# A change to a kernel

A Trainium2 kernel in Tile for eight cores. Each change is traced through the code before it is run; then its result is given, and at the end why.

## The inputs

From the reference program:

~~~python
D_MODEL = 1024
BATCH = 1
SEQ = 2048
DEPTH = 1
D_INNER = 2 * D_MODEL
GLA_WIDTH = D_INNER // 2
MLSTM_WIDTH = D_INNER - GLA_WIDTH
GLA_HEADS = 4
GLA_KEY_WIDTH = GLA_WIDTH // 2
GLA_DK = GLA_KEY_WIDTH // GLA_HEADS
GLA_DV = GLA_WIDTH // GLA_HEADS
GLA_GATE_RANK = 16
GLA_GATE_TAU = 16.0
MLSTM_HEADS = 4
MLSTM_DH = MLSTM_WIDTH // MLSTM_HEADS
QKV_BLOCK = 4
QKV_NBLOCKS = MLSTM_WIDTH // QKV_BLOCK
CONV_WIDTH = 4
CHUNK = 64
EPS = 1e-6
SPLIT_SIZES = (GLA_KEY_WIDTH, GLA_KEY_WIDTH, GLA_WIDTH, GLA_WIDTH, GLA_GATE_RANK, MLSTM_WIDTH, MLSTM_WIDTH)
PROJ_WIDTH = sum(SPLIT_SIZES)
kernel_name = "hymba_style_gla_mlstm_hybrid"
_first_inputs = setup_float32
_narrow_inputs = setup_float32
~~~

The reference program's inputs, by name, type and shape, before any split over the cores:

~~~text
x: bfloat16 [1, 2048, 1024]
norm_g: bfloat16 [1024]
w_in: bfloat16 [1024, 5136]
w_gla_gate_up: bfloat16 [16, 512]
b_gla_gate: bfloat16 [512]
gla_norm_g: bfloat16 [4, 256]
conv_w: bfloat16 [4, 1024]
conv_b: bfloat16 [1024]
w_q_m: bfloat16 [256, 4, 4]
w_k_m: bfloat16 [256, 4, 4]
w_v_m: bfloat16 [256, 4, 4]
w_igate: bfloat16 [3072, 4]
b_igate: bfloat16 [4]
w_fgate: bfloat16 [3072, 4]
b_fgate: bfloat16 [4]
mlstm_norm_g: bfloat16 [4, 256]
mlstm_skip: bfloat16 [1024]
w_out: bfloat16 [2048, 1024]
final_norm_g: bfloat16 [1024]
~~~

## The kernel

This version passes the check below. Parts that the changes do not touch are left out, as marked.

~~~python
import contextlib
import numpy as np
import concourse.bass as bass
import concourse.tile as tile
from concourse import mybir
from concourse.libnrt import (
    PhysicalAddress,
    get_dma_mask_from_physical,
    logical_to_physical_core_id,
)
BF = mybir.dt.bfloat16
F32 = mybir.dt.float32
I32 = mybir.dt.int32
ACT = mybir.ActivationFunctionType
OP = mybir.AluOpType
POOL = mybir.EngineType.Pool
GROUPS = [list(range(8))]
T = 1024
NT = 8
EPS = 1e-6
# ... lines 21 to 43 left out
def kernel(tc: tile.TileContext, ins: dict, outs: list) -> None:
# ... lines 45 to 55 left out
    with st:
        P = st.enter_context(tc.sbuf_pool(name="persist", bufs=1))
        W = st.enter_context(tc.sbuf_pool(name="work", bufs=2))
        J = st.enter_context(tc.sbuf_pool(name="junkp", bufs=1))
        F4 = st.enter_context(tc.sbuf_pool(name="f4", bufs=4))
        T2 = st.enter_context(tc.sbuf_pool(name="t2", bufs=6))
# ... lines 62 to 65 left out
        def bank(dt=F32):
            return PA.tile([128, 512 if dt == F32 else 1024], dt, tag="bank", name="bank")
        def fill(dt=F32):
            return PB.tile([128, 512 if dt == F32 else 1024], dt, tag="fill", name="fill")
# ... lines 70 to 72 left out
        xp = [X4.tile([128, 2, 1024], BF, tag="x4", name=f"x{i}") for i in range(4)]
        uT = P.tile([128, 8, T], BF, name="uT")
        wbuf = P.tile([128, 8192], BF, name="wbuf")
        yrecv = [wbuf[:].rearrange("p (r d) -> p r d", r=8), uT[:]]
        cc = st.enter_context(
            tc.collective(
                replica_groups=GROUPS,
                shared_outs=[grecv[:], recvS[:]] + [o[:] for o in orecv] + [wbuf[:], uT[:]],
# ... lines 81 to 84 left out
        sy.dma_start(out=xp[0][:, 0:1, :], in_=xv[:, 0:1, :])
        sy.dma_start(out=xp[0][:, 1:2, :], in_=xv[:, 1:2, :])
        sy.dma_start(out=xp[1][:], in_=xv[:, 2:4, :])
        ident = P.tile([128, 256], F32, name="ident")
        s.dma_start(out=ident[:], in_=common_d[:, 0:256])
        vecb = P.tile([128, 25], BF, name="vecb")
        s.dma_start(out=vecb[:, 0:8], in_=ins["norm_g"][:].rearrange("(t p) -> p t", p=128))
        halo = T2.tile([3, 1024], BF, tag="t2", name="halo")
# ... lines 93 to 95 left out
        def wload(wt, off, n):
            sy.dma_start(out=wt, in_=w_in[:, bass.ds(off, n)].rearrange("(k p) n -> p k n", p=128))
        wxm = P.tile([128, 8, 256], BF, name="wxm")
        wload(wxm[:], 3088 + h * 256, 256)
        sy.dma_start(out=xp[2][:], in_=xv[:, 4:6, :])
        sy.dma_start(out=xp[3][:], in_=xv[:, 6:8, :])
        ctab = P.tile([128, common_np.shape[1] - 256], F32, name="ctab_s")
        sy.dma_start(out=ctab[:], in_=common_d[:, 256:])
        for t in range(2):
            g.dma_start(out=vecb[:, 8 + t * 4 : 12 + t * 4],
                        in_=ins["conv_w"][:, bass.ds(h * 256 + t * 128, 128)].rearrange("k p -> p k"))
        g.dma_start(out=vecb[:, 16:18], in_=ins["conv_b"][bass.ds(h * 256, 256)].rearrange("(t p) -> p t", p=128))
# ... lines 108 to 122 left out
        for off, n, src in [
# ... lines 124 to 127 left out
        ]:
            g.dma_start(out=vecb[:, off : off + n], in_=src)
        bg = P.tile([128, 2], BF, name="bg")
        for gi, nm in enumerate(("b_igate", "b_fgate")):
            g.dma_start(out=bg[:, gi : gi + 1], in_=ins[nm][bass.ds(h, 1)].partition_broadcast(128))
        wup = P.tile([16, 128], BF, name="wup")
        g.dma_start(out=wup[:], in_=ins["w_gla_gate_up"][:, bass.ds(h * 128, 128)])
        wvr = wbuf[:, 0:2176].rearrange("p (k n) -> p k n", k=8)
        wk = wbuf[:, 2176:3200].rearrange("p (k n) -> p k n", k=8)
        wzg = wbuf[:, 3200:5248].rearrange("p (k n) -> p k n", k=8)
        wzm = wbuf[:, 5248:7296].rearrange("p (k n) -> p k n", k=8)
        v.memset(wbuf[:, 7296:8192], 0.0)
# ... lines 140 to 149 stand in the diff
        def load_wouts():
            for q in range(4):
                sy.dma_start(out=wouts[:, q * 4 : q * 4 + 4, :],
                             in_=w_out[q * 512 : (q + 1) * 512, :].rearrange("(k p) n -> p k n", p=128))
        trif = ctab[:, 0:128]
        pbias = ctab[:, 128:256]
        onesf = ctab[:, 256:384]
        cmask = ctab[0:16, 384:400]
        sel7 = ctab[0:16, 400:528]
        idf = ident[:, 0:128]
        blkf = ident[:, 128:256]
        flag = htab[:, 0:1]
        idb = P.tile([128, 128], BF, name="idb")
        v.tensor_copy(out=idb[:], in_=idf)
        trii = trif.bitcast(I32)
        epsb = P.tile([128, 1], F32, name="epsb")
        v.memset(epsb[:], EPS)
        oneb = P.tile([128, 1], F32, name="oneb")
        v.memset(oneb[:], 1.0)
        zero1 = P.tile([128, 1], F32, name="zero1")
        v.memset(zero1[:], 0.0)
        lnq = P.tile([128, 1], F32, name="lnq")
        v.memset(lnq[:], -0.5 * float(np.log(128.0)))
# ... lines 173 to 184 stand in the diff
        def rms_stats(dst, src, n, t):
            junk = J.tile([128, 1024], BF, tag=f"junk{t % 2}", name="junk")
            if t % 2 == 0:
                s.activation(junk[0:n, :], src, ACT.Square, scale=1.0 / 32, accum_out=dst)
            else:
                v.scalar_tensor_tensor(out=junk[0:n, :], in0=src, scalar=1.0 / 1024, in1=src,
# ... lines 191 to 199 stand in the diff
                for k2 in range(4):
                    for t in range(2):
                        pe.transpose(tw[kk][:, k2 * 256 + t * 128 : k2 * 256 + (t + 1) * 128],
                                     xp[p][:, t, (kk * 4 + k2) * 128 : (kk * 4 + k2 + 1) * 128], idb[:])
            return tw
        def tr_ev(p, tw):
            for k2 in range(4):
                for kk in range(2):
                    k = kk * 4 + k2
                    dst = uT[:, k, p * 256 : (p + 1) * 256]
                    src = tw[kk][:, k2 * 256 : (k2 + 1) * 256]
                    if kk == 0:
# ... lines 212 to 232 stand in the diff
                pe.matmul(bk[:], wxm[:, k, t * 128 : (t + 1) * 128], uT[:, k, n * 512 : (n + 1) * 512],
# ... lines 234 to 302 stand in the diff
        for q in range(6):
            v.tensor_tensor(
                out=bd[:, q, :].rearrange("p (n e) -> p n e", e=4),
                in0=blkf.rearrange("p (n e) -> p n e", e=4),
                in1=bd4[:, q, :].unsqueeze(1).to_broadcast([128, 32, 4]), op=OP.mult)
        def conv(n, t):
            bk = bank()
            for k in range(4):
                pe.matmul(bk[:], dg[:, t, k, :], xmT[:, t, n * 512 + k : n * 512 + k + 512],
                          start=(k == 0), stop=(k == 3))
            s.activation(cT[:, t, n * 512 : (n + 1) * 512], bk[:], ACT.Silu, bias=vec[:, 16 + t : 17 + t])
        conv(0, 0)
        conv(0, 1)
        bdt_ps = fill(BF)
        for q in range(6):
            pe.transpose(bdt_ps[:, q * 128 : (q + 1) * 128], bd[:, q, :], idb[:])
        bdt = T2.tile([128, 1024], BF, tag="t2", name="bdt")
# ... lines 320 to 325 stand in the diff
        for t in range(2):
            pe.matmul(wg_ps[:, t * 8 : t * 8 + 8], bdq(t), wg4[:, :, t, 0, :], start=True, stop=False)
            pe.matmul(wg_ps[:, t * 8 : t * 8 + 8], bdq(2 + t), wg4[:, :, t, 1, :], start=False, stop=True)
            pe.matmul(wg_ps[:, 16 + t * 8 : 24 + t * 8], bdq(4 + t), wg4[:, :, t, 2, :], start=True, stop=True)
        for t in range(2):
            pe.matmul(wg_ps[:, 128 + t * 128 : 256 + t * 128], bdq(2 + t), bdq(t), start=True, stop=True)
        wgc = P.tile([128, 32], BF, name="wgc")
        v.tensor_copy(out=wgc[:], in_=wg_ps[:, 0:32])
# ... lines 334 to 343 stand in the diff
            for t in range(2):
                pe.matmul(gsl, cT[:, t, c * 128 : (c + 1) * 128], wgc[:, t * 8 : t * 8 + 8], start=(t == 0), stop=False)
            for t in range(2):
                pe.matmul(gsl, xmT[:, t, 3 + c * 128 : 3 + (c + 1) * 128], wgc[:, 16 + t * 8 : 24 + t * 8],
                          start=False, stop=(t == 1))
        gpart = P.tile([128, 4, 2, 8, 2], F32, name="gpart")
        for a in range(2):
            v.tensor_copy(out=gpart[:, :, a, :, :],
                          in_=gps[:, 0:64].rearrange("p (c q e) -> p e c q", c=8, q=2))
        inc = cc.remote_dma_broadcast_einops(
            grecv[:], gpart[:].rearrange("p e a c q -> p (e a c q)"), remote_sem=cc.sems[0],
            rearrange="R p (S q) -> S p R q", sizes={"q": 16})
        cc.wait_inc(cc.sems[0], inc, acquire=[grecv[:]])
        vm = P.tile([128, NT, 257], BF, name="vm")
        g.memset(vm[:, :, 256:257], 1.0)
        stg = J.tile([128, 8, 128], BF, tag="junk0", name="stg")
        g.memset(stg[:], 0.0)
# ... lines 361 to 367 stand in the diff
                        in_=grecv[:].rearrange("p (e a) j -> p (a j) e", a=2),
                        axis=mybir.AxisListType.X, op=OP.add)
        ia = P.tile([128, 16], F32, name="ia")
        lm = P.tile([128, 16], F32, name="lm")
        gsv = gsum[:].rearrange("p a c q -> p (a c) q")
        v.tensor_scalar(out=lm[:], in0=gsv[:, :, 1], scalar1=bg[:, 1:2], scalar2=None, op0=OP.add)
        v.tensor_scalar(out=ia[:], in0=gsv[:, :, 0], scalar1=bg[:, 0:1], scalar2=None, op0=OP.add)
        s.activation(lm[:], lm[:], ACT.Softplus, scale=-1.0)
        v.memset(wouts[:, 0:16:4, 0:1], 0.0)
        load_wouts()
        for t in range(6, 8):
            vr_ev(t, vr_mm(t))
        def vm_step(t2):
            bk = fill()
            for t in (0, 1):
                tt = t2 * 2 + t
                for c in range(2):
                    pe.matmul(bk[:, t * 256 + c * 128 : t * 256 + (c + 1) * 128],
                              xmT[:, c, 3 + tt * 128 : 3 + (tt + 1) * 128], bd[:, 4 + c, :], start=True, stop=True)
# ... lines 387 to 393 stand in the diff
        rT = T2.tile([16, T], BF, tag="t2", name="rT")
        v.tensor_copy(out=rT[:], in_=rps[0:16, :])
        vm_step(0)
        vm_step(1)
        tot = P.tile([128, 16], F32, name="tot")
        v.tensor_copy(out=tot[:], in_=bps[:, 16:32])
        inc_ = P.tile([128, 16], F32, name="inc_")
        v.tensor_tensor_scan(out=inc_[:], data0=tot[:], data1=zero1[:].to_broadcast([128, 16]), initial=0.0,
                             op0=OP.add, op1=OP.add)
        Bt = P.tile([128, 16], F32, name="Bt")
        v.tensor_tensor(out=inc_[:], in0=inc_[:], in1=tot[:], op=OP.subtract)
        v.tensor_tensor(out=Bt[:], in0=bps[:, 0:16], in1=inc_[:], op=OP.add)
        gt = P.tile([128, 16], F32, name="gt")
        v.tensor_tensor(out=gt[:], in0=ia[:], in1=Bt[:], op=OP.add)
        L = F4.tile([128, T], F32, tag="f4", name="L")
        Sp = F4.tile([128, T], F32, tag="f4", name="Sp")
        for n in range(2):
            sl = slice(n * 512, (n + 1) * 512)
            zp = bank()
            pe.matmul(zp[:], wup[:], rT[:, sl], start=True, stop=True)
# ... lines 414 to 444 stand in the diff
        v.tensor_copy(out=gT[:], in_=gtp[0:16, 0:128])
        v.tensor_tensor_scan(out=cm[:], data0=gT[:], data1=gT[:], initial=-1e30, op0=OP.max, op1=OP.max)
        dgm = P.tile([16, 16], F32, name="dgm")
        v.tensor_scalar(out=dgm[:], in0=idf[0:16, 0:16], scalar1=cm[:, 127:128], scalar2=None, op0=OP.mult)
        cps = bank()
        pe.matmul(cps[0:16, 0:16], onesf[0:16, 0:16], dgm[:], start=True, stop=True)
        F(4)
        def scan(n):
            sl = slice(n * 512, (n + 1) * 512)
            v.tensor_tensor_scan(out=Sp[:, sl], data0=L[:, sl], data1=zero1[:].to_broadcast([128, 512]),
                                 initial=0.0 if n == 0 else Sp[:, 511:512], op0=OP.add, op1=OP.add)
        off = P.tile([16, 16], F32, name="off")
        v.tensor_tensor(out=off[:], in0=cps[0:16, 0:16], in1=cmask, op=OP.add)
        om = P.tile([16, 1], F32, name="om")
        v.tensor_reduce(out=om[:], in_=off[:], axis=mybir.AxisListType.X, op=OP.max)
        Mx = P.tile([16, 128], F32, name="Mx")
        v.tensor_scalar(out=Mx[:], in0=cm[:], scalar1=om[:], scalar2=0.0, op0=OP.max, op1=OP.max)
        mtp = bank()
        pe.transpose(mtp[:, 0:16], Mx[:], idf[0:16, 0:16])
        pe.matmul(mtp[:, 16:17], sel7, Mx[:, 127:128], start=True, stop=True)
        mb = [bank(), bank()]
        for c in range(8):
# ... lines 467 to 473 stand in the diff
            s.copy(nM[:, n * 4 : n * 4 + 4, :].rearrange("p c t -> p (c t)"), mb[n][:])
        F(8)
        mt = P.tile([128, 16], F32, name="mt")
        v.tensor_tensor(out=mt[:], in0=mtp[:, 0:16], in1=Bt[:], op=OP.subtract)
        Mp = P.tile([128, 9], F32, name="Mp")
        v.tensor_scalar(out=Mp[:, 0:1], in0=mtp[:, 16:17], scalar1=flag, scalar2=None, op0=OP.mult)
        Sp3 = Sp[:].rearrange("p (c t) -> p c t", t=128)
        rf = P.tile([128, 9], F32, name="rf")
        v.tensor_copy(out=rf[:, 0:8], in_=Sp3[:, :, 63])
        v.tensor_copy(out=rf[:, 8:9], in_=Sp[:, T - 1 : T])
        eg2 = P.tile([128, 16], F32, name="eg2")
        v.tensor_tensor(out=eg2[:, 0:8], in0=rf[:, 0:8], in1=rf[:, 1:9], op=OP.subtract)
        v.tensor_scalar(out=eg2[:, 8:16], in0=rf[:, 0:8], scalar1=-1.0, scalar2=None, op0=OP.mult)
# ... lines 487 to 493 stand in the diff
        injg = eg2[:, 8:16]
        v.tensor_copy(out=Mp[:, 1:9], in_=nM[:, :, 127])
        def own(name, src):
            d = P.tile([128, 8], F32, name=name + "d")
            o = P.tile([128, 8], F32, name=name)
            v.tensor_tensor(out=d[:], in0=src[:, 8:16], in1=src[:, 0:8], op=OP.subtract)
            v.scalar_tensor_tensor(out=o[:], in0=d[:], scalar=flag, in1=src[:, 0:8], op0=OP.mult, op1=OP.add)
            return o
# ... lines 502 to 504 left out
        v.tensor_tensor(out=mex[:, 0, :], in0=gow[:], in1=Mp[:, 1:9], op=OP.subtract)
        v.tensor_tensor(out=mex[:, 1, :], in0=Mp[:, 0:8], in1=Mp[:, 1:9], op=OP.subtract)
        v.tensor_scalar(out=mex[:, 2, :], in0=mow[:], scalar1=-2.0,
                        scalar2=float(np.log(EPS)), op0=OP.mult, op1=OP.add)
        s.activation(mex[:], mex[:], ACT.Exp)
        wkx = mex[:, 0, :]
        dec = mex[:, 1, :]
        enm = mex[:, 2, :]
# ... lines 513 to 520 stand in the diff
        F(4)
        kps = bank(BF)
        for c in range(8):
            pe.transpose(kps[:, c * 128 : (c + 1) * 128], kg[:, c * 128 : (c + 1) * 128], idb[:])
        s.copy(ktk[:], kps[:])
        Q = P.tile([128, 2, 256], F32, name="Q")
        Rb = P.tile([128, 8, 256], BF, name="Rb")
        sendS = P.tile([128, 770], BF, name="sendS")
        C = P.tile([128, 2, 2, 257], F32, name="C")
        Cb = P.tile([128, 8, 2, 257], BF, name="Cb")
        def km_step(c):
            bk = bank()
            for d in range(2):
                pe.matmul(bk[:, d * 128 : (d + 1) * 128], cT[:, d, c * 128 : (c + 1) * 128], kq[:, d, :],
                          start=True, stop=True)
            km = W.tile([128, 256], BF, tag="km", name="km")
            s.activation(km[:], bk[:, 0:256], ACT.Copy, scale=wkx[:, c : c + 1])
# ... lines 538 to 544 stand in the diff
                v.scalar_tensor_tensor(out=Q[:, c % 2, :], in0=Q[:, (c - 1) % 2, :], scalar=eg[:, c - 1 : c],
                                       in1=bk[:, 0:256], op0=OP.mult, op1=OP.add)
            s.activation(Rb[:, c + 1, :] if c < 7 else sendS[:, 0:256], Q[:, c % 2, :], ACT.Copy,
                         scale=eg[:, c : c + 1])
        def ml_state(c, km):
            for d in range(2):
                bk = bank()
                pe.matmul(bk[:, 0:257], km[:, d * 128 : (d + 1) * 128], vm[:, c, :], start=True, stop=True)
                nx = (c + 1) % 2
                if c == 0:
                    v.tensor_copy(out=C[:, nx, d, :], in_=bk[:, 0:257])
                else:
                    dst = C[:, nx, d, :] if c < 7 else sendS[:, 256 + d * 257 : 256 + (d + 1) * 257]
                    v.scalar_tensor_tensor(out=dst, in0=C[:, c % 2, d, :], scalar=dec[:, c : c + 1],
                                           in1=bk[:, 0:257], op0=OP.mult, op1=OP.add)
                if c < 7:
                    if d == 0:
                        g.tensor_copy(out=Cb[:, c + 1, d, :], in_=C[:, nx, d, :])
                    else:
                        s.copy(Cb[:, c + 1, d, :], C[:, nx, d, :])
        kmT = X4.tile([128, 2, T], BF, tag="x4", name="kmT")
        def kmT_step(j):
            d, n = j // 2, j % 2
            tw = bank()
            pe.matmul(tw[:], kq[:, d, :], cT[:, d, n * 512 : (n + 1) * 512], start=True, stop=True)
            s.copy(kmT[:, d, n * 512 : (n + 1) * 512], tw[:])
        qe = T2.tile([128, T], BF, tag="t2", name="qe")
        wib = T2.tile([128, T], BF, tag="t2", name="wib")
        wib2 = T2.tile([128, T], BF, tag="t2", name="wib2")
        qgi = T2.tile([128, T], BF, tag="t2", name="qgi")
        E = F4.tile([128, 8, 128], F32, tag="f4", name="E")
        Eb = J.tile([128, 8, 128], BF, tag="junk1", name="Eb")
        qg = P.tile([128, T], BF, name="qg")
        qw = X4.tile([128, 2, T], BF, tag="x4", name="qw")
        qwi = X4.tile([128, 2, T], BF, tag="x4", name="qwi")
        def loop_extra(c):
            if c == 0:
                s.activation(wib[:], wi[:].rearrange("p c t -> p (c t)"), ACT.Exp, scale=-1.0)
            elif c == 2:
                s.activation(wib2[:], nM[:].rearrange("p c t -> p (c t)"), ACT.Exp, scale=-1.0, bias=Mp[:, 0:1])
            elif c == 4:
                s.activation(qe[:], df[:], ACT.Exp, scale=-1.0 / 16, bias=lnq[:])
            elif c == 6:
                s.activation(Eb[:], E[:], ACT.Exp, scale=-1.0)
            if c in (1, 2):
                g.tensor_tensor(out=qw[:, c - 1, :], in0=cT[:, c - 1, :], in1=wib[:], op=OP.mult)
            if c in (4, 5):
                g.tensor_tensor(out=qwi[:, c - 4, :], in0=cT[:, c - 4, :], in1=wib2[:], op=OP.mult)
# ... lines 593 to 595 left out
            if c == 5:
                v.tensor_tensor(out=qg[:], in0=qraw[:], in1=qe[:], op=OP.mult)
            if c >= 6:
                for q in range(4 * (c - 6), 4 * (c - 6) + 4):
                    v.tensor_scalar(out=qgi[:, q * 128 : (q + 1) * 128], in0=qg[:, q * 128 : (q + 1) * 128],
                                    scalar1=injg[:, q : q + 1], scalar2=None, op0=OP.mult)
        kms = km_step(0)
        F(4)
# ... lines 604 to 610 stand in the diff
                kmT_step(c)
            if len(state["pend"]) > 1 or c % 2 == 1:
                if state["pend"]:
                    ev_one()
            F(2)
            loop_extra(c)
        rs = cc.sems[1]
        for arm in tc.SwitchCoreId([POOL], n=512):
            ph = logical_to_physical_core_id((arm.logical ^ 1) % 128, arm.node_id_4, trn_type="TRN2")
            pa = PhysicalAddress.from_phys(ph)
# ... lines 621 to 626 stand in the diff
            sl = slice(n * 512, (n + 1) * 512)
            s.activation(szT[:, c : c + 2, sl], szT[:, c : c + 2, sl], ACT.Silu)
        xres = P.tile([128, 2, 1024], BF, name="xres")
        for r in range(2):
            for a in range(2):
                sy.dma_start(out=xres[a * 64 : (a + 1) * 64, r, :],
                             in_=x[bass.ds(pid * 64 + (a * 1024 + r * 512), 64), :])
        ini = P.tile([128, 770], BF, name="ini")
# ... lines 635 to 637 left out
        PO = st.enter_context(tc.psum_pool(name="po", bufs=4))
        PC = st.enter_context(tc.psum_pool(name="pc", bufs=1))
        oT = [T2.tile([128, 2, 512], BF, tag="t2", name=f"oT{r}") for r in range(4)]
        def fill2():
            return PC.tile([128, 512], F32, tag="acc", name="accf")
        yout = [None, None]
        state["fill"] = fill2
        def cs(c):
            return slice(c * 128, (c + 1) * 128)
        def spair():
            return PZ.tile([128, 2, 128], F32, tag="sp", name="sp")
        def gla_a(pr):
            c0 = pr * 2
            sp = spair()
            for i in range(2):
                pe.matmul(sp[:, i, :], kg[:, cs(c0 + i)], qg[:, cs(c0 + i)], start=True, stop=True)
            v.copy_predicated(out=stg[:, c0 : c0 + 2, :], mask=trii.unsqueeze(1).to_broadcast([128, 2, 128]),
                              data=sp[:])
            return None
        def gla_b(pr, sm):
            c0 = pr * 2
# ... lines 659 to 665 stand in the diff
            return [og[:, 0:256], og[:, 256:512]]
        def gla_q(pr, views):
            ss = W.tile([128, 2], F32, tag="ssg", name="ssg")
            for i in range(2):
                j1 = W.tile([128, 256], BF, tag="j1", name="j1")
# ... lines 671 to 677 stand in the diff
                s.activation(on[:, i, :], views[i][:, 0:256], ACT.Copy, scale=ss[:, i : i + 1])
            return on
        def tr_step(on):
            tp = PT.tile([128, 512], BF, tag="tp", name="tp")
            for e in range(2):
                for i in range(2):
                    pe.transpose(tp[:, (e * 2 + i) * 128 : (e * 2 + i + 1) * 128], on[:, i, e * 128 : (e + 1) * 128], idb[:])
            return tp
        def gla_c(pr, tp):
            c0 = pr * 2
            r, o2 = pr // 2, (pr % 2) * 256
            for e in range(2):
                v.scalar_tensor_tensor(out=oT[r][:, e, o2 : o2 + 256], in0=tp[:, e * 256 : (e + 1) * 256],
                                       scalar=vec[:, 22 + e : 23 + e], in1=szT[:, e, c0 * 128 : c0 * 128 + 256],
                                       op0=OP.mult, op1=OP.mult)
            if pr % 2 == 1:
                exchange(r)
        def ml_a(pr):
            c0 = pr * 2
            sp = spair()
            for i in range(2):
                for d in range(2):
                    pe.matmul(sp[:, i, :], kmT[:, d, cs(c0 + i)], cT[:, d, cs(c0 + i)], start=(d == 0), stop=(d == 1))
            sm = W.tile([128, 2, 128], BF, tag="sm", name="sm")
            v.tensor_tensor(out=sm[:], in0=sp[:], in1=Eb[:, c0 : c0 + 2, :], op=OP.mult)
            return sm
        def ml_b(pr, sm):
            c0 = pr * 2
            views = []
            for i in range(2):
                c = c0 + i
                omm = PO.tile([128, 512], F32, tag="o", name="om")
# ... lines 710 to 716 left out
                views.append(omm)
            return views
        def ml_q(pr, views):
            ss = W.tile([128, 2], F32, tag="ssm", name="ssm")
            dn = W.tile([128, 2], F32, tag="dn", name="dn")
            for i in range(2):
                s.activation(dn[:, i : i + 1], views[i][:, 256:257], ACT.Square, scale=float(EPS ** 0.5))
                j1 = W.tile([128, 256], BF, tag="j1", name="j1")
                s.activation(j1[:], views[i][:, 0:256], ACT.Square, scale=1.0 / 16, accum_out=ss[:, i : i + 1])
            return ss, dn
        def ml_r(pr, ss, dn):
            c0 = pr * 2
            for i in range(2):
                v.scalar_tensor_tensor(out=ss[:, i : i + 1], in0=dn[:, i : i + 1], scalar=enm[:, c0 + i : c0 + i + 1],
                                       in1=ss[:, i : i + 1], op0=OP.max, op1=OP.add)
            rsq(ss[:])
        def ml_c(pr, tp):
            c0 = pr * 2
            r, o2 = pr // 2, (pr % 2) * 256
            tmp = W.tile([128, 2, 256], BF, tag="tmp", name="tmp")
            tsl = slice(c0 * 128, c0 * 128 + 256)
            for e in range(2):
                v.scalar_tensor_tensor(out=tmp[:, e, :], in0=tp[:, e * 256 : (e + 1) * 256],
                                       scalar=vec[:, 20 + e : 21 + e], in1=sc[:, e, tsl], op0=OP.mult, op1=OP.add)
            v.tensor_tensor(out=oT[2 + r][:, :, o2 : o2 + 256], in0=tmp[:], in1=szT[:, 2:4, tsl], op=OP.mult)
            if pr % 2 == 1:
                exchange(2 + r)
        def exchange(q):
            rs = cc.sems[2 + q]
# ... lines 746 to 789 stand in the diff
            rs = cc.sems[6 + r]
            for arm in tc.SwitchCoreId([POOL], n=512):
                rk = arm.logical % 8
                b0 = arm.logical - rk
                phs = [logical_to_physical_core_id((b0 + i) % 128, arm.node_id_4, trn_type="TRN2") for i in range(8)]
                masks = [get_dma_mask_from_physical(phs[i], phs[0]) for i in range(8)]
                if rk == 0:
                    cc.wait_inc(rs, sum(bin(m).count("1") for m in masks[1:]), acquire=[yrecv[r]])
                else:
                    pa = PhysicalAddress.from_phys(phs[0])
                    cc.remote_dma(yrecv[r][:, rk, :], yo[:], remote_sem=rs, pid=pa.pnc,
                                  routing_id=arm.pa.rid, dma_engine_mask=masks[rk])
# ... lines 802 to 826 left out
        v.tensor_scalar(out=ini[:], in0=recvS[:], scalar1=flag, scalar2=None, op0=OP.mult)
        silu_z(0, 0)
        B(0)
        Rr(0)
        for u in range(NU):
            on = on_step(vs[u], qs[u][0])
            if u + 1 < NU:
                B(u + 1)
            if u + 2 < NU:
                A(u + 2)
            if u + 1 < NU:
                Rr(u + 1)
# ... lines 839 to 867 stand in the diff
            sync = P.tile([1, 2], BF, name="sync")
            sy.dma_start(out=sync[:], in_=orecv[3][0:1, 0, 0, 0:2])
            store(0)
            own_rows(1)
            store(1)
        man.__exit__(None, None, None)
~~~

## The check

Each version is built for the chip and then run in the instruction-level simulator with its race detector on. The run must end, and the outputs must be finite and agree with the reference within bounds. A version can fail by a data race, a semaphore race, a deadlock, NaN or inf, wrong values, a read of memory that it has not written, or a refusal by the build. The simulator fills memory that was never written with NaN and refuses most reads of bytes that still belong to an earlier tile. Tile gives a tile its slot at its first write; tiles of one tag take their slots in the order in which the code first writes them, while other ready work may be reordered; a deadlock over slots is found when the kernel is built.

## Change 1, to the kernel above

~~~diff
--- before.py
+++ after.py
@@ -140,10 +140,10 @@
         wq = T2.tile([128, 8, 128], BF, tag="t2", name="wq")
         wload(wvr[:, :, 256:272], 3072, 16)
         wload(wvr[:, :, 0:256], 1024 + h * 256, 256)
+        wload(wq[:], h * 128, 128)
         wload(wk, 512 + h * 128, 128)
         wload(wzg, 2048 + h * 256, 256)
         wload(wzm, 4112 + h * 256, 256)
-        wload(wq[:], h * 128, 128)
         wouts = P.tile([128, 16, 1024], BF, name="wouts")
         fg = P.tile([128, 1024], BF, name="fg")
         sy.dma_start(out=fg[:], in_=ins["final_norm_g"][:].partition_broadcast(128))
@@ -173,12 +173,9 @@
         nhalf = P.tile([128, 4], F32, name="nhalf")
         v.memset(nhalf[:], -0.5)
         warm = P.tile([128, 1], F32, name="warm")
-        s.activation(warm[:], oneb[:], ACT.Silu)
+        s.activation(warm[:], oneb[:], ACT.Sqrt)
         vec = P.tile([128, 25], F32, name="vec")
         v.tensor_copy(out=vec[:, 0:8], in_=vecb[:, 0:8])
-        g.tensor_copy(out=vec[:, 18:25], in_=vecb[:, 18:25])
-        nbg = P.tile([128, 1], F32, name="nbg")
-        g.tensor_scalar(out=nbg[:], in0=vecb[:, 24:25], scalar1=-1.0, scalar2=None, op0=OP.mult)
         ssq = P.tile([128, 9], F32, name="ssq")
         rstd = P.tile([128, 9], F32, name="rstd")
         hT = P.tile([128, 8, 3], BF, name="hT")
@@ -191,9 +188,9 @@
                                        op0=OP.mult, op1=OP.mult, accum_out=dst)
         def rsq(d):
             g.tensor_tensor(out=d, in0=d, in1=nhalf[0 : d.shape[0], 0 : d.shape[1]], op=OP.pow)
-        def rstd_of(dst, src):
-            v.tensor_scalar(out=dst, in0=src, scalar1=EPS, scalar2=None, op0=OP.add)
-            rsq(dst)
+        def rstd_of(dst, src, n=128):
+            s.activation(dst, src, ACT.Sqrt, bias=epsb[0:n, :])
+            v.reciprocal(out=dst, in_=dst)
         def transposes(p):
             tw = [fill(BF), fill(BF)]
             for kk in range(2):
@@ -212,21 +209,16 @@
                         s.activation(dst, src, ACT.Copy, scale=vec[:, k : k + 1])
                     else:
                         v.tensor_scalar(out=dst, in0=src, scalar1=vec[:, k : k + 1], scalar2=None, op0=OP.mult)
-        rB = P.tile([128, T], F32, name="rB")
         xmT = P.tile([128, 2, 3 + T], BF, name="xmT")
         cT = P.tile([128, 2, T], BF, name="cT")
         def stats(p):
             for t in (2 * p, 2 * p + 1):
                 rms_stats(ssq[:, t : t + 1], xp[p][:, t % 2, :], 128, t)
-        def rstds(n):
-            sl = slice(n * 4, n * 4 + 4)
-            rstd_of(rstd[:, sl], ssq[:, sl])
-        def rows(n):
-            bk = bank()
-            for t in range(4):
-                pe.matmul(bk[:, t * 128 : (t + 1) * 128],
-                          rstd[:, n * 4 + t : n * 4 + t + 1].to_broadcast([128, 128]), idf, start=True, stop=True)
-            s.copy(rB[:, n * 512 : (n + 1) * 512], bk[:])
+        def norm_x(p):
+            rstd_of(rstd[:, 2 * p : 2 * p + 2], ssq[:, 2 * p : 2 * p + 2])
+            for t in range(2):
+                v.tensor_scalar(out=xp[p][:, t, :], in0=xp[p][:, t, :], scalar1=rstd[:, 2 * p + t : 2 * p + t + 1],
+                                scalar2=None, op0=OP.mult)
         def xm_mm(n, t):
             bk = bank()
             for k in range(8):
@@ -234,69 +226,104 @@
                           start=(k == 0), stop=(k == 7))
             return bk
         def xm_ev(n, t, bk):
-            v.tensor_tensor(out=xmT[:, t, 3 + n * 512 : 3 + (n + 1) * 512], in0=bk[:],
-                            in1=rB[:, n * 512 : (n + 1) * 512], op=OP.mult)
+            dst = xmT[:, t, 3 + n * 512 : 3 + (n + 1) * 512]
+            if t == 0:
+                s.copy(dst, bk[:])
+            else:
+                v.tensor_copy(out=dst, in_=bk[:])
         man = tc.manual_schedule(engines={mybir.EngineType.PE, mybir.EngineType.Activation, mybir.EngineType.DVE, POOL})
         man.__enter__()
         hn = T2.tile([3, 1024], BF, tag="t2", name="hn")
+        stats(0)
+        norm_x(0)
+        stats(1)
+        t0 = transposes(0)
+        norm_x(1)
+        tr_ev(0, t0)
+        t1 = transposes(1)
         rms_stats(ssq[0:3, 8:9], halo[:], 3, 0)
-        rstd_of(rstd[0:3, 8:9], ssq[0:3, 8:9])
+        rstd_of(rstd[0:3, 8:9], ssq[0:3, 8:9], 3)
+        stats(2)
+        norm_x(2)
+        tr_ev(1, t1)
         v.tensor_scalar(out=hn[:], in0=halo[:], scalar1=rstd[0:3, 8:9], scalar2=flag[0:3, :],
                         op0=OP.mult, op1=OP.mult)
-        t0 = transposes(0)
-        t1 = transposes(1)
-        tr_ev(0, t0)
-        stats(0)
-        tr_ev(1, t1)
         b00 = xm_mm(0, 0)
         t2 = transposes(2)
+        stats(3)
+        norm_x(3)
+        tr_ev(2, t2)
+        b01 = xm_mm(0, 1)
         t3 = transposes(3)
-        tr_ev(2, t2)
-        stats(1)
-        tr_ev(3, t3)
         hb = bank(BF)
         for k in range(8):
             pe.transpose(hb[:, k * 4 : k * 4 + 3], hn[:, k * 128 : (k + 1) * 128], idb[0:3, 0:3])
+        xm_ev(0, 0, b00)
+        tr_ev(3, t3)
         v.tensor_tensor(out=hT[:], in0=hb[:, 0:32].rearrange("p (k c) -> p k c", c=4)[:, :, 0:3],
                         in1=vec[:, 0:8].unsqueeze(2).to_broadcast([128, 8, 3]), op=OP.mult)
-        b01 = xm_mm(0, 1)
-        rstds(0)
-        rows(0)
-        stats(2)
+        xm_ev(0, 1, b01)
         hps = bank()
         for t in range(2):
             for k in range(8):
                 pe.matmul(hps[:, t * 4 : t * 4 + 3], wxm[:, k, t * 128 : (t + 1) * 128], hT[:, k, :],
                           start=(k == 0), stop=(k == 7))
-        xm_ev(0, 0, b00)
-        xm_ev(0, 1, b01)
         v.tensor_copy(out=xmT[:, :, 0:3], in_=hps[:, 0:8].rearrange("p (t c) -> p t c", c=4)[:, :, 0:3])
-        stats(3)
-        vg = P.tile([128, NT, 256], BF, name="vg")
-        rtok = P.tile([128, NT, 16], BF, name="rtok")
+        vg = P.tile([128, NT, 272], BF, name="vg")
         def vr_mm(t):
             tw = fill()
             for k in range(8):
                 pe.matmul(tw[:, 0:272], uT[:, k, t * 128 : (t + 1) * 128], wvr[:, k, :], start=(k == 0), stop=(k == 7))
             return tw
         def vr_ev(t, tw):
-            rs_ = rstd[:, t : t + 1]
             if t % 2 == 0:
-                s.activation(rtok[:, t, :], tw[:, 256:272], ACT.Copy, scale=rs_)
-                s.activation(vg[:, t, :], tw[:, 0:256], ACT.Copy, scale=rs_)
+                s.copy(vg[:, t, :], tw[:, 0:272])
             else:
-                v.tensor_scalar(out=rtok[:, t, :], in0=tw[:, 256:272], scalar1=rs_, scalar2=None, op0=OP.mult)
-                v.tensor_scalar(out=vg[:, t, :], in0=tw[:, 0:256], scalar1=rs_, scalar2=None, op0=OP.mult)
-        b0 = xm_mm(1, 0)
-        rstds(1)
-        rows(1)
-        b1 = xm_mm(1, 1)
+                v.tensor_copy(out=vg[:, t, :], in_=tw[:, 0:272])
+        qraw = T2.tile([128, T], BF, tag="t2", name="qraw")
+        ke = T2.tile([128, T], BF, tag="t2", name="ke")
+        kg = P.tile([128, T], BF, name="kg")
+        szT = P.tile([128, 4, T], BF, name="szT")
+        items = [(wq[:], 0, "q", qraw[:], n) for n in range(2)] + [(wk, 0, "k", kg[:], n) for n in range(2)]
+        for n in range(2):
+            items += [(wzg if c < 2 else wzm, (c % 2) * 128, "z" if n == 0 or c < 2 else "s", szT[:, c, :], n)
+                      for c in range(4)]
+        state = {"i": 0, "k": 0, "bk": None, "pend": [], "fill": fill, "ev": 0}
+        def ev_one():
+            bk, kind, dst, n = state["pend"].pop(0)
+            sl = slice(n * 512, (n + 1) * 512)
+            if kind == "k":
+                v.tensor_tensor(out=dst[:, sl], in0=bk[:], in1=ke[:, sl], op=OP.mult)
+            elif kind == "s":
+                s.activation(dst[:, sl], bk[:], ACT.Silu)
+            else:
+                state["ev"] += 1
+                if state["ev"] % 2:
+                    s.copy(dst[:, sl], bk[:])
+                else:
+                    v.tensor_copy(out=dst[:, sl], in_=bk[:])
+        def F(m):
+            while m > 0 and state["i"] < len(items):
+                wt, col, kind, dst, n = items[state["i"]]
+                if state["k"] == 0:
+                    state["bk"] = state["fill"]()
+                k = state["k"]
+                pe.matmul(state["bk"][:], wt[:, k, col : col + 128], uT[:, k, n * 512 : (n + 1) * 512],
+                          start=(k == 0), stop=(k == 7))
+                state["k"] += 1
+                m -= 1
+                if state["k"] == 8:
+                    state["pend"].append((state["bk"], kind, dst, n))
+                    state["k"] = 0
+                    state["i"] += 1
         v.tensor_copy(out=vec[:, 8:18], in_=vecb[:, 8:18])
         dg = P.tile([128, 2, 4, 128], BF, name="dg")
         for t in range(2):
             for k in range(4):
                 v.tensor_scalar(out=dg[:, t, k, :], in0=idb[:], scalar1=vec[:, 8 + t * 4 + k : 9 + t * 4 + k],
                                 scalar2=None, op0=OP.mult)
+        b0 = xm_mm(1, 0)
+        b1 = xm_mm(1, 1)
         xm_ev(1, 0, b0)
         xm_ev(1, 1, b1)
         bd = P.tile([128, 6, 128], BF, name="bd")
@@ -320,6 +347,10 @@
         v.tensor_copy(out=bdt[:, 0:768], in_=bdt_ps[:, 0:768])
         conv(1, 0)
         conv(1, 1)
+        F(8)
+        v.tensor_copy(out=vec[:, 18:25], in_=vecb[:, 18:25])
+        nbg = P.tile([128, 1], F32, name="nbg")
+        v.tensor_scalar(out=nbg[:], in0=vecb[:, 24:25], scalar1=-1.0, scalar2=None, op0=OP.mult)
         def bdq(q):
             return bdt[:, q * 128 : (q + 1) * 128]
         wg_ps = fill()
@@ -334,10 +365,9 @@
         kq = P.tile([128, 2, 128], BF, name="kq")
         v.tensor_scalar(out=kq[:].rearrange("p t c -> p (t c)"), in0=wg_ps[:, 128:384], scalar1=1.0 / 16,
                         scalar2=None, op0=OP.mult)
-        tw0 = vr_mm(0)
-        vr_ev(0, tw0)
-        tw1 = vr_mm(1)
-        vr_ev(1, tw1)
+        F(8)
+        ev_one()
+        ev_one()
         gps = bank()
         for c in range(NT):
             gsl = gps[:, c * 8 : c * 8 + 8]
@@ -361,7 +391,7 @@
         sc = X4.tile([128, 2, T], BF, tag="x4", name="sc")
         for c in range(2):
             g.tensor_scalar(out=sc[:, c, :], in0=cT[:, c, :], scalar1=vec[:, 18 + c : 19 + c], scalar2=None, op0=OP.mult)
-        for t in range(2, 6):
+        for t in range(6):
             vr_ev(t, vr_mm(t))
         gsum = P.tile([128, 2, 8, 2], F32, name="gsum")
         v.tensor_reduce(out=gsum[:].rearrange("p a c q -> p (a c q)"),
@@ -387,7 +417,7 @@
             s.copy(vm[:, t2 * 2 : t2 * 2 + 2, 0:256], bk[:].rearrange("p (t e) -> p t e", t=2))
         rps = bank(BF)
         for t in range(NT):
-            pe.transpose(rps[0:16, t * 128 : (t + 1) * 128], rtok[:, t, :], idb[:])
+            pe.transpose(rps[0:16, t * 128 : (t + 1) * 128], vg[:, t, 256:272], idb[:])
         bps = bank()
         pe.matmul(bps[:, 0:16], trif, lm[:], start=True, stop=True)
         pe.matmul(bps[:, 16:32], onesf, lm[:], start=True, stop=True)
@@ -414,31 +444,6 @@
             s.activation(L[:, sl], zp[:], ACT.Softplus, scale=-1.0, bias=nbg[:])
         gtp = bank()
         pe.transpose(gtp[0:16, 0:128], gt[:], idf)
-        kraw = T2.tile([128, T], BF, tag="t2", name="kraw")
-        qraw = T2.tile([128, T], BF, tag="t2", name="qraw")
-        szT = P.tile([128, 4, T], BF, name="szT")
-        items = [(wk, 0, kraw[:], n) for n in range(2)] + [(wq[:], 0, qraw[:], n) for n in range(2)]
-        for n in range(2):
-            items += [(wzg if c < 2 else wzm, (c % 2) * 128, szT[:, c, :], n) for c in range(4)]
-        state = {"i": 0, "k": 0, "bk": None, "pend": [], "fill": fill}
-        def ev_one():
-            bk, dst, n = state["pend"].pop(0)
-            sl = slice(n * 512, (n + 1) * 512)
-            v.tensor_tensor(out=dst[:, sl], in0=bk[:], in1=rB[:, sl], op=OP.mult)
-        def F(m):
-            while m > 0 and state["i"] < len(items):
-                wt, col, dst, n = items[state["i"]]
-                if state["k"] == 0:
-                    state["bk"] = state["fill"]()
-                k = state["k"]
-                pe.matmul(state["bk"][:], wt[:, k, col : col + 128], uT[:, k, n * 512 : (n + 1) * 512],
-                          start=(k == 0), stop=(k == 7))
-                state["k"] += 1
-                m -= 1
-                if state["k"] == 8:
-                    state["pend"].append((state["bk"], dst, n))
-                    state["k"] = 0
-                    state["i"] += 1
         F(8)
         cm = P.tile([16, 128], F32, name="cm")
         gT = P.tile([16, 128], F32, name="gT")
@@ -467,7 +472,6 @@
             pe.matmul(mb[c // 4][:, (c % 4) * 128 : (c % 4 + 1) * 128],
                       htab[0:16, 1 + c : 2 + c].to_broadcast([16, 128]), Mx[:], start=True, stop=True)
         scan(0)
-        ev_one()
         scan(1)
         nM = F4.tile([128, 8, 128], F32, tag="f4", name="nM")
         for n in range(2):
@@ -487,7 +491,6 @@
         df = F4.tile([128, T], F32, tag="f4", name="df")
         v.tensor_tensor(out=df[:].rearrange("p (c t) -> p c t", t=128), in0=Sp3,
                         in1=rf[:, 0:8].unsqueeze(2).to_broadcast([128, 8, 128]), op=OP.subtract)
-        ke = T2.tile([128, T], BF, tag="t2", name="ke")
         s.activation(ke[:], df[:], ACT.Exp, scale=1.0 / 16)
         s.activation(eg2[:], eg2[:], ACT.Exp, scale=1.0 / 16)
         eg = eg2[:, 0:8]
@@ -513,8 +516,7 @@
         wi = F4.tile([128, 8, 128], F32, tag="f4", name="wi")
         g.tensor_tensor(out=wi[:], in0=nM[:], in1=Mp[:, 0:8].unsqueeze(2).to_broadcast([128, 8, 128]), op=OP.subtract)
         ev_one()
-        kg = P.tile([128, T], BF, name="kg")
-        v.tensor_tensor(out=kg[:], in0=kraw[:], in1=ke[:], op=OP.mult)
+        ev_one()
         ktk = T2.tile([128, T], BF, tag="t2", name="ktk")
         vm_step(2)
         vm_step(3)
@@ -538,7 +540,7 @@
             return km
         def gla_state(c):
             bk = bank()
-            pe.matmul(bk[:, 0:256], ktk[:, c * 128 : (c + 1) * 128], vg[:, c, :], start=True, stop=True)
+            pe.matmul(bk[:, 0:256], ktk[:, c * 128 : (c + 1) * 128], vg[:, c, 0:256], start=True, stop=True)
             if c == 0:
                 v.tensor_copy(out=Q[:, 0, :], in_=bk[:, 0:256])
             else:
@@ -604,7 +606,7 @@
         for c in range(8):
             gla_state(c)
             nkm = km_step(c + 1) if c < 7 else None
-            F(3 if c < 4 else 2)
+            F(2)
             ml_state(c, kms)
             kms = nkm
             if c < 4:
@@ -621,6 +623,7 @@
             cc.remote_dma(recvS[:], sendS[:], remote_sem=rs, pid=pa.pnc, routing_id=arm.pa.rid,
                           dma_engine_mask=0xFFFF)
         cc.wait_inc(rs, 16, acquire=[recvS[:]])
+        F(8 - state["k"])
         while state["pend"]:
             ev_one()
         def silu_z(c, n):
@@ -659,7 +662,7 @@
             og = PO.tile([128, 512], F32, tag="o", name="og")
             for i in range(2):
                 o_ = og[:, i * 256 : (i + 1) * 256]
-                pe.matmul(o_, stg[:, c0 + i, :], vg[:, c0 + i, :], start=True, stop=False)
+                pe.matmul(o_, stg[:, c0 + i, :], vg[:, c0 + i, 0:256], start=True, stop=False)
                 if c0 + i:
                     pe.matmul(o_, qg[:, cs(c0 + i)], Rb[:, c0 + i, :], start=False, stop=False)
                 pe.matmul(o_, qgi[:, cs(c0 + i)], ini[:, 0:256], start=False, stop=True)
@@ -671,7 +674,8 @@
                 s.activation(j1[:], views[i], ACT.Square, scale=1.0 / 16, accum_out=ss[:, i : i + 1])
             return ss, None
         def gla_r(pr, ss, dn):
-            rstd_of(ss[:], ss[:])
+            v.tensor_scalar(out=ss[:], in0=ss[:], scalar1=EPS, scalar2=None, op0=OP.add)
+            rsq(ss[:])
         def on_step(views, ss):
             on = W.tile([128, 2, 256], BF, tag="on", name="on")
             for i in range(2):
@@ -746,44 +750,38 @@
             inc = cc.remote_dma_broadcast_einops(
                 orecv[q][:], oT[q][:], remote_sem=rs, rearrange="R p c (S t) -> S p c R t", sizes={"t": 64})
             cc.wait_inc(rs, inc, acquire=[orecv[q][:]])
-        def outmm(q, n, late):
-            if late:
-                acc = PO.tile([128, 512], F32, tag="o", name="acco")
-            else:
-                acc = PC.tile([128, 512], F32, tag="acc", name="acc")
+        def part(acc, q, n, start, stop):
             for hh in range(4):
                 for c in range(2):
                     row = (q // 2) * 8 + hh * 2 + c
                     pe.matmul(acc[:], orecv[q][:, c, 2 * hh : 2 * hh + 2, :].rearrange("p a t -> p (a t)"),
                               wouts[:, row, n * 512 : (n + 1) * 512],
-                              start=(hh == 0 and c == 0), stop=(hh == 3 and c == 1))
-            return acc
-        yacc, yy, ysv = [None, None], [None, None], [None, None]
+                              start=(start and hh == 0 and c == 0), stop=(stop and hh == 3 and c == 1))
+        accs, yf, ysv = {}, [None, None], [None, None]
         def outg(r, n, late=False):
+            if late:
+                accs[r, n] = PO.tile([128, 512], F32, tag="o", name="acco")
+            else:
+                accs[r, n] = PC.tile([128, 512], F32, tag="acc", name="acc")
+            part(accs[r, n], r, n, True, False)
+            pe.matmul(accs[r, n][:], idb[:], xres[:, r, n * 512 : (n + 1) * 512], start=False, stop=False)
+        def outm(r, n):
             if n == 0:
-                yacc[r] = F4.tile([128, 1024], F32, tag="f4", name=f"yacc{r}")
-            acc = outmm(r, n, late)
-            v.tensor_tensor(out=yacc[r][:, n * 512 : (n + 1) * 512], in0=acc[:],
-                            in1=xres[:, r, n * 512 : (n + 1) * 512], op=OP.add)
-        def outm(r, n, late=False):
-            if n == 0:
-                yy[r] = F4.tile([128, 1024], F32, tag="f4", name=f"y{r}")
+                yf[r] = F4.tile([128, 1024], F32, tag="f4", name=f"yf{r}")
                 ysv[r] = P.tile([128, 4], F32, name=f"ys{r}")
-            y, ys = yy[r], ysv[r]
             sl = slice(n * 512, (n + 1) * 512)
-            acc = outmm(2 + r, n, late)
-            v.tensor_tensor(out=y[:, sl], in0=acc[:], in1=yacc[r][:, sl], op=OP.add)
+            acc = accs[r, n]
+            part(acc, 2 + r, n, False, True)
             jj = W.tile([128, 512], BF, tag="jj", name="jj")
-            s.activation(jj[:], y[:, sl], ACT.Square, scale=1.0 / 32, accum_out=ys[:, n : n + 1])
-            eng = g if n == 0 else v
-            eng.tensor_tensor(out=yacc[r][:, sl], in0=y[:, sl], in1=fg[:, sl], op=OP.mult)
+            s.activation(jj[:], acc[:], ACT.Square, scale=1.0 / 32, accum_out=ysv[r][:, n : n + 1])
+            v.tensor_tensor(out=yf[r][:, sl], in0=acc[:], in1=fg[:, sl], op=OP.mult)
         def outn(r):
             ys = ysv[r]
             yo = T2.tile([128, 1024], BF, tag="t2", name=f"yout{r}")
             v.scalar_tensor_tensor(out=ys[:, 2:3], in0=ys[:, 0:1], scalar=EPS, in1=ys[:, 1:2], op0=OP.add, op1=OP.add)
             g.tensor_tensor(out=ys[:, 3:4], in0=ys[:, 2:3], in1=nhalf[:, 0:1], op=OP.pow)
-            s.activation(yo[:, 0:512], yacc[r][:, 0:512], ACT.Copy, scale=ys[:, 3:4])
-            v.tensor_scalar(out=yo[:, 512:1024], in0=yacc[r][:, 512:1024], scalar1=ys[:, 3:4], scalar2=None, op0=OP.mult)
+            s.activation(yo[:, 0:512], yf[r][:, 0:512], ACT.Copy, scale=ys[:, 3:4])
+            v.tensor_scalar(out=yo[:, 512:1024], in0=yf[r][:, 512:1024], scalar1=ys[:, 3:4], scalar2=None, op0=OP.mult)
             yout[r] = yo
         def gather(r):
             yo = yout[r]
@@ -839,29 +837,23 @@
             tp = tr_step(on)
             k, p = units[u]
             (gla_c if k == "g" else ml_c)(p, tp)
-            if u < 4:
+            if u < 2:
                 F(8)
                 ev_one()
             if u == 0:
                 silu_z(2, 0)
             if u == 2:
                 silu_z(0, 1)
-            if u == 4:
-                silu_z(2, 1)
-            if u == 4:
-                outg(0, 0)
-            if u == 5:
-                outg(0, 1)
-            if u == 6:
-                outm(0, 0)
-        outm(0, 1)
+            if u in (5, 6):
+                outg(0, u - 5)
+                outm(0, u - 5)
         outn(0)
+        gather(0)
         outg(1, 0, True)
         outg(1, 1, True)
-        outm(1, 0, True)
-        outm(1, 1, True)
+        outm(1, 0)
+        outm(1, 1)
         outn(1)
-        gather(0)
         gather(1)
         with tc.manual_schedule(engines={mybir.EngineType.SP}):
             own_rows(0)
~~~

### Trace

1. The hunks, in the diff's order.
   - The `wq` load moves before `wk`. `warm` uses Sqrt. The Pool writes of `vec[:, 18:25]` and `nbg` go, and return on VectorE after `conv(1, 1)`.
   - `rstd_of` becomes ScalarE Sqrt plus VectorE reciprocal. `rB`, `rstds` and `rows` go. `norm_x` scales `xp` in place.
   - `xm_ev` and `vr_ev` become plain copies. `rtok` folds into `vg`, now 272 wide.
   - `items`, `ev_one` and `F` move earlier, q comes first, and `kraw` goes. Tags are `t2` and `fill`.
   - `vr_mm(0)` and `vr_mm(1)` move. The loop's `F` counts change, and `F(8 - state["k"])` is added.
   - The output accumulates both halves and `xres` in one bank (`acc` or `o`). `yf` replaces `yacc` and `y`. `gather(0)` moves up.

2. Does `norm_x` alter data that another reader needs raw? `stats(p)` is emitted before `norm_x(p)`, and `transposes(p)` after it. The residual comes from DRAM into `xres`. The halo has its own `hn`. `ssq` holds a mean square because (1/32)^2 = 1/1024, so sqrt(ss + EPS) then reciprocal is the former power -1/2. `epsb[0:n, :]` is [3,1] for the halo and was set by `v.memset(epsb[:], EPS)`. `uT` is now normalized, so each dropped `rB` or `rstd` factor is already applied once.

3. Does every reader see `vec` written? `tr_ev` uses columns 0:8. `dg` and `conv` use 8:18, copied before `dg`. `sc` uses 18 and 19, and `nbg` feeds the `L` activation; both come after the moved writes. Closed for the printed readers.

4. `vg[:, t, 0:272]` holds 256 values and 16 gate inputs. `rps` reads `vg[:, t, 256:272]` after t = 6, 7 are evacuated. `gla_state` and `gla_b` slice 0:256. Space: `vg` grows 8·16·2 = 256 bytes, `rtok` frees 256 and `rB` frees 4096.

5. The `t2` slots, six, by first write: halo, wq, hn, bdt, qraw, rT, ke, ktk, wib, wib2, qe, qgi. The seventh, ke, takes halo's slot; ktk takes hn's or wq's, since wq ends with the second early `F(8)`. At c=4 the live ones are qraw, ktk, wib2, qe and perhaps wib: five. ke is released by the two k evacuations. At the end the four oT, yout0 and yout1 make six at most; qgi has its last read in the last `gla_b`, before yout0. No cycle over slots here.

6. The fill counts. The two early `F(8)` calls give q0 and q1, and two `ev_one` calls write both halves of `qraw`. Then F(8), F(4), F(8) add 20: k0 and k1 complete, z0 stands at 4. `pend` is [k0, k1] at the double `ev_one`. Both multiply by `ke`, written earlier by Exp of `df`, and `kps` reads `kg` only afterwards. Does `ke` need a matmul queued behind the blocked fill? Its printed chain is `L`, `Sp`, `rf`, `df`; its matmuls, and those of `cps`, `mtp` and `mb` whose readers stand ahead of it in the queues, precede the last of these F(8) calls, where z0 starts. Closed.

7. In the loop z0 is complete and z1 stands at 4. c=0: 6, then 8, `pend` [z0, z1]. c=1: z2 starts before `ml_state(1)`, while z0's evacuation is emitted after it. That needs three `fill` slots, and the `PB` line is left out. With two slots TensorE would stop on z2 while VectorE waits for `ml_state`. The passing counts settle it: 28 matmuls before the loop, c=0 adds 3 and 2, giving 33, so item 4 starts with items 2 and 3 pending, ahead of `gla_state(1)`, and the evacuation follows that. Two slots would have deadlocked there, so at least three exist, and the new code holds no more than three. c=7 ends with item 9 at 4 and `pend` [item 8].

8. Can a partly built bank outlive the pool change? Total is 76 = 9·8 + 4, so `F(8 - state["k"])` is F(4). It finishes item 9, and the `while` empties `pend`. Items 10 and 11 run at u = 0 and 1 in `PC` with Silu at evacuation. That covers `szT` channels 2 and 3 of n=1, so dropping `silu_z(2, 1)` is right. Items 8 and 9 get `silu_z(0, 1)` at u=2, once each. Items 6 and 7 are evacuated at c=5 and c=7, before `silu_z(2, 0)`.

9. The output accumulator: the first matmul of part r starts; the identity matmul adds `xres` (both operands bf16 in SBUF); part 2+r ends. Each (r, n) has its bank to itself while it accumulates, so no start clears the bits of another still open, the zero region being one bank as the Trainium skill's PSUM page states. `acc` has one slot: outg(0,0), outm(0,0), then outg(0,1); the readers of the first precede the second's first write. ScalarE and VectorE both read `acc`, tracked accesses of one tile. The multiply by `fg` has one PSUM input. The late pair takes two of four `o` slots after all units.

10. Is `orecv[2]` ready at u=5, where outm(0,0) stood at u=6 before? The `units` list is left out. Exchange(2) follows the second mLSTM pair. The printed silu calls place n=0 channels 2,3 at u=0 and n=1 channels 0,1 at u=2, which suits four n=0 units first, hence u=3 for that exchange. This is likely, not certain.

11. `gather(0)` earlier: peers write rank 0's `wbuf`. Its last read there is item 11 at u=1. A peer sends only after outm(0,·), which needs rank 0's exchange(2), whose data depend on later TensorE transposes in that same queue; matmuls complete in program order by the Trainium skill's TensorE page. So the reads are over. Rank 0's Pool waits for the peers' first sends, which need only exchanges already issued on every core. `yout0` is written before the send and `yout1` takes another slot. No cycle.

12. Queue order near the start: `hb` needs `hn`, emitted earlier on VectorE; `hT` follows `hb`; `hps` follows `hT`. `tr_ev(3)` needs only `t3`. No engine waits on something behind itself.

13. The riskiest new access is the read of `orecv[2]` at u=5, closed only by the implied unit order. The earlier write into `wbuf` is closed by the exchange chain of step 11. The fill holding is closed by step 7. No printed line leads to a failure, so a pass is the forecast, with a remainder for the hidden lines.

Verdict before the run: it passes the check (chance of passing: 80 in 100).

### Result

The version passed the check.

## Why change 1 passed

A near version deadlocked:

~~~text
concourse.bass_interp.DeadlockException: Deadlock detected!
Core 0, ins I-1561, BassTilePoolBoundary (release boundary of pool pb) from kernel.py::637 deadlocked waiting for instruction I-1633, InstMatmult from kernel.py::311 to complete in instruction I-1561
Core 0, ins I-1561, BassTilePoolBoundary (release boundary of pool pb) from kernel.py::637 deadlocked waiting for instruction I-1634, InstMatmult from kernel.py::311 to complete in instruction I-1561
Core 0, ins I-1561, BassTilePoolBoundary (release boundary of pool pb) from kernel.py::637 deadlocked waiting for instruction I-1642, InstTensorCopy from kernel.py::304 to complete in instruction I-1561
[cut]
~~~

From that version to this one:

~~~diff
--- before.py
+++ after.py
@@ -624,4 +624,5 @@
                           dma_engine_mask=0xFFFF)
         cc.wait_inc(rs, 16, acquire=[recvS[:]])
+        F(8 - state["k"])
         while state["pend"]:
             ev_one()
~~~

The place that could most easily break is the boundary where the fill pool `pb` is released and `po` and `pc` open. In the passing version, `F` issues 44 matmuls before the loop and 8 × (2 + 2) = 32 in it. That makes 76 = 9·8 + 4, so item 9 holds half a bank.

The added `F(8 - state["k"])` issues the missing 4, and `while state["pend"]` evacuates items 8 and 9. Every access to a `pb` bank then precedes the boundary.

Without that line, the `F(8)` at u = 0 would finish item 9 in its old bank, after the boundary. The message shows this: "release boundary of pool pb" waits for `InstMatmult` I-1633 and I-1634 and for `InstTensorCopy` I-1642. The copy fits item 9, the eighth evacuation counted by `state["ev"]`, which is even and so takes `v.tensor_copy`. That the two matmuls are among item 9's last four is likely.

The rule comes from the message: the release boundary waits for the tile's accessors, and these stand behind it. In the earlier kernel the counts were 28 + 4·5 + 4·4 = 64, exactly 8 items, so no bank straddled the boundary.

On a chip. No chip run of this version is shown, and a pass in the simulator leaves that open.

The trace in hindsight. The forecast was right. Step 8 decided it: 76 matmuls, F(4) finishing item 9, then the drain. Step 11 is false at "Rank 0's Pool waits for the peers' first sends": the printed `cc.wait_inc` in `gather` has no `block_collective`, so it only announces a count. It holds no engine; later accesses of `yrecv[r]` wait. Its conclusion of no cycle stands. Step 13 ranks the read of `orecv[2]` above the pool boundary, where the near version broke. Step 10 guesses the left-out `units` order, and step 7 infers the left-out size of `PB`, soundly, from the passing counts. The pass settles both doubts in the simulator.

To carry over. When a change alters how many matmuls an incremental fill issues before a pool is released, sum the counts and check that no item is half built or unevacuated at that boundary.
